# A change to a kernel

A Trainium2 kernel in Tile. Each change is traced through the code before it is run; then its result is given, and at the end why.

## The inputs

From the reference program:

~~~python
D_MODEL = 1024
BATCH = 1
SEQ = 128
DEPTH = 1
DEC_BATCH = 1
DEC_SEQ = 512
PAST_LEN = 128
GRID_W = 64
D_MIX = D_MODEL
M_HEADS = 4
M_HEAD_DIM = 128
M_WIDTH = M_HEADS * M_HEAD_DIM
M_CHUNK = 64
A_HEADS = 8
A_NOPE = 64
A_ROPE = 32
A_QK = A_NOPE + A_ROPE
A_VDIM = 64
A_WIDTH = A_HEADS * A_VDIM
Q_LORA = 384
KV_LORA = 256
ROPE_BASE = 10000.0
D_FF = 4 * D_MODEL
EPS = 1e-6
Q_BLOCK = 128
IN_SIZES = (M_WIDTH, M_WIDTH, M_WIDTH, M_WIDTH, 4 * M_HEADS, Q_LORA, KV_LORA, A_ROPE)
N_IN = 4 * M_WIDTH + 4 * M_HEADS + Q_LORA + KV_LORA + A_ROPE
kernel_name = "hymba_mlstm_mla_prefix_diffusion_step"
_drawn_inputs = setup_inputs
def setup_inputs(seed: int = 0) -> dict:
    key = jax.random.key(seed)
    ks = jax.random.split(key, 32)
    f32 = jnp.float32
    def nrm(k, shape, s):
        return s * jax.random.normal(k, shape, f32)
    L = DEPTH
    i_bias = nrm(ks[20], (L, 2, 1, M_HEADS), 0.1)
    f_bias = jnp.linspace(3.0, 6.0, M_HEADS, dtype=f32) + nrm(ks[21], (L, 2, 1, M_HEADS), 0.1)
    return {
        "x_prompt": nrm(ks[0], (BATCH, SEQ, D_MODEL), 1.0),
        "x_sample": nrm(ks[1], (DEC_BATCH, DEC_SEQ, D_MODEL), 1.0),
        "cache_mla_ckv": nrm(ks[2], (DEC_BATCH, L, PAST_LEN, KV_LORA), 1.0),
        "cache_mla_krope": nrm(ks[3], (DEC_BATCH, L, PAST_LEN, A_ROPE), 1.0),
        "state_mlstm_C": nrm(ks[4], (DEC_BATCH, L, 2, M_HEADS, M_HEAD_DIM, M_HEAD_DIM), 0.05),
        "state_mlstm_n": nrm(ks[5], (DEC_BATCH, L, 2, M_HEADS, M_HEAD_DIM), 0.5),
        "state_mlstm_m": jax.random.uniform(ks[6], (DEC_BATCH, L, 2, M_HEADS), f32, -1.0, 2.0),
        "c": nrm(ks[7], (DEC_BATCH, D_MODEL), 1.0),
        "c_ctx": nrm(ks[8], (D_MODEL,), 1.0),
        "norm1_g": 1.0 + nrm(ks[9], (L, D_MODEL), 0.02),
        "norm2_g": 1.0 + nrm(ks[10], (L, D_MODEL), 0.02),
        "w_ada": nrm(ks[11], (L, D_MODEL, 6 * D_MODEL), 0.5 * D_MODEL ** -0.5),
        "b_ada": nrm(ks[12], (L, 6 * D_MODEL), 0.02),
        "w_in": nrm(ks[13], (L, D_MODEL, N_IN), D_MODEL ** -0.5),
        "mlstm_gate_b": jnp.concatenate([i_bias, f_bias], axis=2).reshape(L, 4 * M_HEADS),
        "mlstm_norm_g": 1.0 + nrm(ks[14], (L, M_WIDTH), 0.02),
        "q_lora_g": 1.0 + nrm(ks[15], (L, Q_LORA), 0.02),
        "kv_lora_g": 1.0 + nrm(ks[16], (L, KV_LORA), 0.02),
        "w_q_up": nrm(ks[17], (L, Q_LORA, A_HEADS * A_QK), Q_LORA ** -0.5),
        "w_kv_up": nrm(ks[18], (L, KV_LORA, A_HEADS * (A_NOPE + A_VDIM)), KV_LORA ** -0.5),
        "q_head_g": 1.0 + nrm(ks[19], (L, A_QK), 0.02),
        "k_head_g": 1.0 + nrm(ks[22], (L, A_QK), 0.02),
        "w_out": nrm(ks[23], (L, D_MIX, D_MODEL), D_MIX ** -0.5),
        "w_mlp_up": nrm(ks[24], (L, D_MODEL, D_FF), D_MODEL ** -0.5),
        "w_mlp_down": nrm(ks[25], (L, D_FF, D_MODEL), D_FF ** -0.5),
    }
def setup_inputs(seed=0):
    import zlib
    import numpy as np
    out = dict(_drawn_inputs(seed))
    spreads = {}
    factors = {'cache_mla_ckv': 8.0,
     'cache_mla_krope': 8.0,
     'state_mlstm_C': 8.0,
     'state_mlstm_n': 4.006,
     'state_mlstm_m': 5.195,
     'norm2_g': 7.005,
     'mlstm_norm_g': 8.0,
     'q_lora_g': 8.0,
     'kv_lora_g': 2.755,
     'q_head_g': 8.0,
     'k_head_g': 8.0}
    for name, (base, spread) in spreads.items():
        noise = np.random.default_rng([zlib.crc32(name.encode()), seed]).standard_normal(out[name].shape)
        drawn = base * np.exp(spread * noise) if base else spread * noise
        out[name] = jnp.asarray(drawn.astype(out[name].dtype))
    for name, factor in factors.items():
        out[name] = (out[name] * factor).astype(out[name].dtype)
    return out
~~~

## The kernel

This version passes the check below. Parts that the changes do not touch are left out, as marked.

~~~python
from contextlib import ExitStack
import numpy as np
import concourse.bass as bass
import concourse.tile as tile
from concourse import mybir
from concourse.masks import make_identity
from concourse._compat import with_exitstack
F32 = mybir.dt.float32
F32R = mybir.dt.float32r
I32 = mybir.dt.int32
AF = mybir.ActivationFunctionType
ALU = mybir.AluOpType
AX = mybir.AxisListType
PSUM = bass.MemoryType.PSUM
DRAM = bass.MemoryType.DRAM
P = 128
D = 1024
KT = D // P
TL = 512
TC = 128
T = TL + TC
HT = T // 2
NT = T // P
MH = 4
AH = 8
NOPE = 64
ROPE = 32
QK = NOPE + ROPE
VD = 64
QL = 384
KL = 256
FF = 4096
EPS = 1e-6
NEG = -1e30
UNIT = 2580
KVC = KL + ROPE + 16
VC = P + 1
NG = 8
ORD = "xxxxaawaawaawaaw"
SW = HT + 2
ORDER = ("M1", "M6", "M7", "M5", "M2", "M4", "M3")
ORDER0 = ("M1", "M5", "M2", "M6", "M7", "M4", "M3")
PRE = 4
LATER = ORDER[PRE:]
@with_exitstack
def hybrid_layer(ctx: ExitStack, tc: tile.TileContext, d, o):
    nc = tc.nc
    V, S, G, PE = nc.vector, nc.scalar, nc.gpsimd, nc.tensor
    const = ctx.enter_context(tc.tile_pool(name="const", bufs=1))
    upool = ctx.enter_context(tc.tile_pool(name="upool", bufs=8))
    stp = ctx.enter_context(tc.tile_pool(name="stp", bufs=2))
    whp = ctx.enter_context(tc.tile_pool(name="whp", bufs=3))
    wlp = ctx.enter_context(tc.tile_pool(name="wlp", bufs=3))
    php = ctx.enter_context(tc.tile_pool(name="php", bufs=2))
    wwp = ctx.enter_context(tc.tile_pool(name="wwp", bufs=3))
    mqp = ctx.enter_context(tc.tile_pool(name="mqp", bufs=2))
    tp = ctx.enter_context(tc.tile_pool(name="tp", bufs=7))
    sp = ctx.enter_context(tc.tile_pool(name="sp", bufs=2))
    psd = ctx.enter_context(tc.tile_pool(name="psd", bufs=2, space=PSUM))
    pss = ctx.enter_context(tc.tile_pool(name="pss", bufs=4, space=PSUM))
    drp = ctx.enter_context(tc.tile_pool(name="drp", bufs=1, space=DRAM))
    S.preload_act_table_set("exp_and_others")
    def U(name, dt=F32):
        return upool.tile([P, UNIT], dt, tag="u", name=name)
    def U2(pool, name, dt=F32):
        return pool.tile([P, 8 * SW], dt, tag="u2", name=name)
    def view(t, off, *shape):
        n = int(np.prod(shape))
        v = t[:, off:off + n]
        if len(shape) == 1:
            return v
        names = "abcd"[:len(shape)]
        return v.rearrange("p (%s) -> p %s" % (" ".join(names), " ".join(names)), **dict(zip(names, shape)))
    def Tt(name, dt=F32, n=T):
        t = tp.tile([P, 646], dt, tag="t", name=name)
        return t[:, :n]
    def Pp(name, dt=F32, n=T):
        return tp.tile([P, 646], dt, tag="pp", name=name, bufs=2)[:, :n]
    def sm(name, shape, dt=F32, bufs=2):
        return sp.tile(shape, dt, tag=name, name=name, bufs=bufs)
    def psD(name):
        return psd.tile([P, 1024], F32, tag="d", name=name)
    def psS(name):
        return pss.tile([P, 512], F32, tag="s", name=name)
    def f(ap):
        return ap.bitcast(F32)
    def split(hi, lo, src, eng=V):
        S.copy(hi, src)
        return eng.tensor_tensor(out=lo, in0=src, in1=f(hi), op=ALU.subtract)
    chunks = []
    def add(key, ap):
        chunks.append((key, ap))
    for i in range(4):
        add(("mv", i), d["w_mv"][:, 2 * i:2 * i + 2].rearrange("p a b -> p (a b)"))
    for i, n in enumerate((3, 3, 2)):
        add(("kv", i), d["w_kv"][:, i * 3:i * 3 + n].rearrange("p a b -> p (a b)"))
    ada_order = [(nb, q) for nb in (4, 5, 8, 9, 6, 7, 10, 11) for q in range(2)]
    ada_it = iter(ada_order)
    def add_ada(n):
        for _ in range(n):
            nb, q = next(ada_it)
            add(("ada", nb, q), d["w_ada"][nb, q])
    for i in range(4):
        add(("ql", i), d["w_ql"][:, 2 * i:2 * i + 2].rearrange("p a b -> p (a b)"))
        add_ada(2)
    for h in range(MH):
        for w in range(3):
            add(("qko", h, w), d["w_qko"][h * 3 + w])
    for hf in range(2):
        add(("kup", hf), d["w_kup"][hf].rearrange("p a b -> p (a b)"))
    for hf in range(2):
        add(("qup", hf, 0), d["w_qup"][hf, :, 0:2].rearrange("p a b -> p (a b)"))
        add(("qup", hf, 1), d["w_qup"][hf, :, 2:3].rearrange("p a b -> p (a b)"))
        add_ada(4)
    for m in range(KT):
        add(("out", m), d["w_out"][m])
    def add_up(p, names):
        if names is not LATER:
            add(("pair", p), d["w_up"][p])
        for name in names:
            add(("up", p, name), None)
    add_up(0, ORDER0)
    for g in range(NG):
        add_up(2 * g + 1, ORDER)
        if g < NG - 1:
            add_up(2 * g + 2, ORDER[:PRE])
        for m in range(KT // 2):
            add(("down", g, m), d["w_down"][g, m])
        if g < NG - 1:
            add_up(2 * g + 2, LATER)
    state = dict(dma=0, spl=0, get=0, x=0)
    staged, ready = {}, {}
    def wdma(upto):
        while state["dma"] < min(upto, len(chunks)):
            i = state["dma"]
            key, ap = chunks[i]
            n = ap.shape[-1]
            if key[0] == "ada":
                t = U2(php, f"st{i}")
                nc.sync.dma_start(out=t[:, :n], in_=ap)
                ready[i] = t
                state["dma"] += 1
                continue
            t = stp.tile([P, 1024], F32, tag="st", name=f"st{i}")
# ... lines 145 to 147 left out
    def wsplit(upto):
        while state["spl"] < min(upto, len(chunks)):
# ... lines 150 to 155 left out
            hi = whp.tile([P, 1024], F32R, tag="wh", name=f"wh{i}")
            lo = wlp.tile([P, 1024], F32R, tag="wl", name=f"wl{i}")
            split(hi[:, :n], lo[:, :n], t[:, :n], G if i < 2 else V)
            ready[i] = (hi, lo)
            state["spl"] += 1
    def wget(key, ahead=3):
        i = state["get"]
        assert chunks[i][0] == key, (chunks[i][0], key)
        wsplit(i + 1)
        wdma(i + 4)
        wsplit(i + ahead)
        state["get"] += 1
        return ready.pop(i)
    live = dict(wh=0, wl=0, st=0, sp=1)
    wsrc = {}
    def plain(p):
        return p == 1 or p > 0 and p % 2 == 0
    def half_sum(p, name, a, b, op):
        t = wwp.tile([P, 512], F32, tag="W", name=f"{name}_{p}")
        G.tensor_tensor(out=t, in0=a, in1=b, op=op)
        wsrc[p][name] = t
    def stage():
# ... lines 178 to 182 left out
        if key[0] == "pair":
# ... lines 184 to 190 left out
            else:
# ... lines 192 to 194 left out
                x, y = (stp.tile([P, 1024], F32, tag="st", name=f"st{i}{k}") for k in range(2))
# ... lines 196 to 198 left out
        else:
# ... lines 200 to 202 left out
            t = stp.tile([P, 1024], F32, tag="st", name=f"st{i}")
# ... lines 204 to 207 left out
    def cut():
# ... lines 209 to 212 left out
        if key[0] == "up":
# ... lines 214 to 219 left out
            A = wsrc[p]
# ... lines 221 to 229 left out
            u = pool.tile([P, 1024], F32R, tag=tag, name=f"wu{i}")
# ... lines 231 to 241 left out
        else:
# ... lines 243 to 247 left out
            hi = whp.tile([P, 1024], F32R, tag="wh", name=f"wh{i}")
            lo = wlp.tile([P, 1024], F32R, tag="wl", name=f"wl{i}")
# ... lines 250 to 254 left out
        return True
    def wnext(key):
        if "par" not in live:
            live["par"] = 0
            live["st"] = len(staged)
            live[state["get"] - 1] = ("wh", "wl")
            for i in range(state["get"] - 1, state["spl"]):
                live[i] = ("wh", "wl")
                live["wh"] += 1
                live["wl"] += 1
        for tag in live.pop(state["get"] - 1, ()):
            live[tag] -= 1
        while True:
            moved = state["dma"] < len(chunks) and stage()
            moved = (state["spl"] < len(chunks) and cut()) or moved
            if not moved:
                break
        i = state["get"]
        while chunks[i][0][0] == "pair":
            i += 1
        assert chunks[i][0] == key, (chunks[i][0], key)
        state["get"] = i + 1
        return ready.pop(i)
    ident = const.tile([P, P], F32, name="ident")
    make_identity(nc, ident)
    ones = const.tile([P, P], F32, name="ones")
    V.memset(ones, 1.0)
    mean_col = const.tile([P, 2], F32, name="mean_col")
    V.memset(mean_col, 1.0 / D)
    mhalf = const.tile([P, 1], F32, name="mhalf")
    V.memset(mhalf, -0.5)
    small = const.tile([P, 98], F32, name="small")
# ... lines 287 to 304 left out
    mask = const.tile([P, 2, P], F32, name="mask")
    G.dma_start(out=mask, in_=d["mask"])
    def rsqrt(out, src):
        n = src.shape[-1]
        G.tensor_tensor(out=out, in0=src, in1=mhalf.broadcast_to([P, n]), op=ALU.pow)
    def rsqrt_v(y, x):
        n = x.shape[-1]
        t = sm("nwt", [P, 24], bufs=1)[:, :n]
        V.tensor_scalar(out=y.bitcast(I32), in0=x.bitcast(I32), scalar1=-0.5, scalar2=float(0x5F3759DF), op0=ALU.mult, op1=ALU.add)
        V.tensor_scalar(out=x, in0=x, scalar1=-0.5, scalar2=None, op0=ALU.mult)
        for _ in range(3):
            V.tensor_tensor(out=t, in0=y, in1=y, op=ALU.mult)
            V.tensor_tensor(out=t, in0=t, in1=x, op=ALU.mult)
            V.scalar_tensor_tensor(out=y, in0=t, scalar=1.5, in1=y, op0=ALU.add, op1=ALU.mult)
    th = sm("cth", [P, 16], bufs=1)
    S.activation(out=th, in_=cond, func=AF.Tanh, scale=0.5)
    sil = const.tile([P, 16], F32, name="sil")
    sz = const.tile([P, KT, 32], F32, name="sz")
    V.memset(sz, 0.0)
    V.scalar_tensor_tensor(out=sil, in0=th, scalar=1.0, in1=cond, op0=ALU.add, op1=ALU.mult)
    V.tensor_scalar(out=sz[:, :, 0:2], in0=sil.rearrange("p (k c) -> p k c", c=2), scalar1=0.5, scalar2=None, op0=ALU.mult)
    modT = const.tile([P, 48, 2], F32, name="modT")
    def strips(ps, n, q, w):
        for j in range(4):
            k, c = j // 2, slice((j % 2) * n, (j % 2) * n + n)
            PE.matmul(ps[32 * j:32 * j + 32, 0:n], lhsT=sz[:, 2 * q + k, :], rhs=w[:, k, c], start=q == 0, stop=q == 3, tile_position=(0, 32 * j))
    def mod_cols(n, c0, step, ps):
        rows, pt = Tt(f"m4{c0}", n=n), ps[:, 256:512]
        S.copy(rows, ps[:, 0:n])
        nb = n // P
        for m in range(nb):
            PE.matmul(pt[:, m * 4:m * 4 + 4], lhsT=rows[:, m * P:(m + 1) * P], rhs=small[:, 94:98], start=True, stop=True)
        for k in range(2):
            c = slice(c0 + k * step, c0 + k * step + nb)
            V.tensor_tensor(out=modT[:, c, :], in0=pt[:, 0:4 * nb].rearrange("p (m n c) -> p m n c", n=2, c=2)[:, :, k],
                            in1=bada[:, c].unsqueeze(2).broadcast_to([P, nb, 2]), op=ALU.add)
    fps = {}
    def ada_first(g, q0=0, q1=4):
        if q0 == 0:
            fps[g] = psS(f"ada{g}")
        for q in range(q0, q1):
            strips(fps[g], 256, q, adu[2 * g + q // 2][:, 2 * (q % 2):2 * (q % 2) + 2])
        if q1 == 4:
            mod_cols(256, 2 * g, 8, fps[g])
    ada_key = iter(ada_order)
    ada_ps = {}
    def ada_steps(n):
        for _ in range(n):
            nb, q = next(ada_key)
            if q == 0:
                ada_ps[0] = psS(f"ada{nb}")
            w = view(wget(("ada", nb, q)), 0, 2, 2, 512)
            for k in range(2):
                strips(ada_ps[0], 256, 2 * q + k, w[:, k])
            if q == 1:
                mod_cols(256, 4 * nb, 2, ada_ps[0])
    def rstd_bc(pc, name):
        ms = sm("ms", [P, NT], bufs=1)
        V.tensor_scalar(out=ms, in0=pc[:, 0:2 * NT].rearrange("p (a b) -> p a b", b=2)[:, :, 0], scalar1=EPS, scalar2=None, op0=ALU.add)
        rs = sm("rs", [P, NT], bufs=1)
        rsqrt_v(rs, ms)
        pbs = [psS(name + "_pb0"), psS(name + "_pb1")]
        dst = [pbs[0][:, i * P:(i + 1) * P] for i in range(4)] + [pbs[1][:, 0:P]]
        for i in range(NT):
            PE.matmul(dst[i], lhsT=rs[:, i:i + 1].broadcast_to([P, P]), rhs=ident, start=True, stop=True)
        return pbs[0], pbs[1][:, 0:P]
    def xk(k):
        return x3[k // 4][:, k % 4, :]
    pc = psS("n1_pc")
    accx = Tt("accx")
    for k in range(KT):
        sq = accx if k == 0 else Tt(f"sqx{k}")
        S.activation(out=sq, in_=xk(k), func=AF.Square)
# ... lines 378 to 384 left out
    acol1 = const.tile([P, KT, 2], F32, name="acol1")
    hh = [U("hh0", F32R), U("hh1", F32R)]
    hl = [U("hl0", F32R), U("hl1", F32R)]
    def kview(us):
        return [view(us[k // 4], (k % 4) * T, T) for k in range(KT)]
    HH, HL = kview(hh), kview(hl)
    for g in range(4):
# ... lines 392 to 399 left out
        V.tensor_scalar(out=acol1[:, c2], in0=modT[:, 8 + 2 * g:10 + 2 * g, :], scalar1=1.0, scalar2=None, op0=ALU.add)
        V.tensor_tensor(out=acol1[:, c2], in0=acol1[:, c2], in1=n1g[:, c2].unsqueeze(2).broadcast_to([P, 2, 2]), op=ALU.mult)
# ... lines 402 to 407 left out
    def mm3(out, lh, ll, rh, rl, start, stop):
        PE.matmul(out, lhsT=lh, rhs=rh, start=start, stop=False)
        PE.matmul(out, lhsT=lh, rhs=rl, start=False, stop=False)
        PE.matmul(out, lhsT=ll, rhs=rh, start=False, stop=stop)
# ... lines 412 to 433 left out
        V.tensor_copy(out=mv32[:, i, :, 0:P], in_=ps_mv[i].rearrange("p (a b) -> p a b", a=MH))
# ... lines 435 to 437 left out
    krn = const.tile([P, 6, ROPE], F32, name="krn")
    G.dma_start(out=krn[:, 4, :], in_=d["krope"])
# ... lines 440 to 448 left out
        st = Tt(f"kvs{i}", n=KVC)
        V.tensor_copy(out=st, in_=ps_kv[i])
        S.activation(out=ckn[:, i, :], in_=ps_kv[i][:, 0:KL], func=AF.Square, accum_out=ss1[:, i:i + 1])
        kvs.append(st)
        V.tensor_copy(out=krn[:, kslot, :], in_=st[:, KL:KL + ROPE])
        V.tensor_copy(out=gi[:, i, :].rearrange("p (a b) -> p a b", a=2)[:, :, 0:4],
                      in_=st[:, KL + ROPE:KL + ROPE + 8].rearrange("p (a b) -> p a b", a=2))
        V.tensor_copy(out=gf[:, i, :].rearrange("p (a b) -> p a b", a=2)[:, :, 0:4],
                      in_=st[:, KL + ROPE + 8:KL + ROPE + 16].rearrange("p (a b) -> p a b", a=2))
    V.tensor_scalar(out=ss1, in0=ss1, scalar1=1.0 / KL, scalar2=EPS, op0=ALU.mult, op1=ALU.add)
    rsqrt(rr1, ss1)
    for i in range(NT):
        V.tensor_scalar(out=ckn[:, i, :], in0=kvs[i][:, 0:KL], scalar1=rr1[:, i:i + 1], scalar2=None, op0=ALU.mult)
    G.dma_start(out=o["krope"], in_=krn[:, 5, :])
# ... lines 463 to 468 left out
    R = [view(ru, k * T, T)[0:64] for k in range(4)] + [view(ru2, k * T, T)[0:64] for k in range(4)]
# ... lines 470 to 473 left out
    V.scalar_tensor_tensor(out=r_l, in0=r_f, scalar=-1.0, in1=r_f, op0=ALU.mult, op1=ALU.max)
    S.activation(out=r_l, in_=r_l, func=AF.Exp, scale=-1.0)
    S.activation(out=r_l, in_=r_l, func=AF.Ln, bias=1.0)
    V.scalar_tensor_tensor(out=r_l, in0=r_f, scalar=0.0, in1=r_l, op0=ALU.min, op1=ALU.subtract)
    def scan(dst, src, op, init_l, init_c):
        for dr in range(2):
            p_ = slice(32 * dr, 32 * dr + 32)
            st = 1 if dr == 0 else -1
            for c0, c1, init in ((0, TL, init_l), (TL, T, init_c)):
                dv, sv = dst[p_, c0:c1], src[p_, c0:c1]
                if dr:
                    dv, sv = dv[:, ::-1], sv[:, ::-1]
                iv = init if isinstance(init, float) else init[p_, 0:1]
                V.tensor_tensor_scan(out=dv, data0=sv, data1=sv, initial=iv, op0=op, op1=ALU.bypass)
    scan(r_b, r_l, ALU.add, 0.0, 0.0)
    V.tensor_tensor(out=r_a, in0=r_i, in1=r_b, op=ALU.subtract)
    scan(r_ng, r_a, ALU.max, m0, 0.0)
    V.tensor_tensor(out=r_m, in0=r_b, in1=r_ng, op=ALU.add)
    S.activation(out=r_w[:, 0:TL], in_=r_ng[:, 0:TL], func=AF.Exp, scale=-1.0, bias=m0)
    V.tensor_scalar(out=r_ng, in0=r_ng, scalar1=-1.0, scalar2=None, op0=ALU.mult)
    r_e = r_f
    S.activation(out=r_e, in_=r_m, func=AF.Exp, scale=-1.0)
    G.dma_start(out=o["m"][0], in_=r_m[0:4, T - 1:T])
    G.dma_start(out=o["m"][1], in_=r_m[32:36, TL:TL + 1])
    ngd = drp.tile([8, T], F32, name="ngd")
    G.dma_start(out=ngd[0:4], in_=r_ng[0:4, :])
    G.dma_start(out=ngd[4:8], in_=r_ng[32:36, :])
    cols = const.tile([P, 3, NT, 2, 4], F32, name="cols")
# ... lines 502 to 506 left out
        V.tensor_copy(out=cols[:, ci, 0:nt].rearrange("p t d h -> p (t d) h"),
                      in_=pc[:, 0:nt * 64].rearrange("p (t b) -> p t b", b=32)[:, :, 0:4])
    a_col, e_col, w_col = cols[:, 0], cols[:, 1], cols[:, 2]
    late = Pp("late", n=512)
    G.dma_start(out=late, in_=d["late"])
    hg, rope = view(late, 0, 2, QK), view(late, 192, 2, NT, ROPE)
    cg = const.tile([P, 2, NT, ROPE], F32, name="cg")
    sg_ = const.tile([P, 2, NT, ROPE], F32, name="sg_")
    for w in range(2):
        g_ = hg[:, w, NOPE:QK].unsqueeze(1).broadcast_to([P, NT, ROPE])
        V.tensor_tensor(out=cg[:, w], in0=rope[:, 0], in1=g_, op=ALU.mult)
        gs = hg[:, w, NOPE:QK].rearrange("p (a b) -> p a b", a=2)[:, ::-1, :]
        V.tensor_tensor(out=sg_[:, w].rearrange("p t (a b) -> p t a b", a=2), in0=rope[:, 1].rearrange("p t (a b) -> p t a b", a=2),
                        in1=gs.unsqueeze(1).broadcast_to([P, NT, 2, 16]), op=ALU.mult)
# ... lines 521 to 526 left out
        V.tensor_copy(out=qln[:, i, :], in_=ps_ql[i])
    V.tensor_scalar(out=ss2, in0=ss2, scalar1=1.0 / QL, scalar2=EPS, op0=ALU.mult, op1=ALU.add)
    rsqrt(rr2, ss2)
    for i in range(NT):
        V.tensor_scalar(out=qln[:, i, :], in0=qln[:, i, :], scalar1=rr2[:, i:i + 1], scalar2=None, op0=ALU.mult)
    mix = [U("mix0")]
    mix_m = view(mix[0], 0, MH, T)
    scale_k = float(P) ** -0.5
    def mmT(out, w, xh, xl, nk, k0=0, k1=None):
        hi, lo = w
        for k in range(k0, k1 or nk):
            c = slice(k * P, (k + 1) * P)
            for wt, xt in ((hi, xh), (hi, xl), (lo, xh)):
                for hf in range(2):
                    PE.matmul(out[:, hf * 512:hf * 512 + HT], lhsT=wt[:, c], rhs=xt[k][:, hf * HT:(hf + 1) * HT],
                              start=(k == 0 and xt is xh and wt is hi), stop=(k == nk - 1 and wt is lo))
    def two(ps):
        return ps.rearrange("p (a b) -> p a b", a=2)[:, :, 0:HT]
    def tw(t):
        return t.rearrange("p (a b) -> p a b", a=2)
# ... lines 547 to 556 left out
        ps = psD(f"mo{h}")
# ... lines 558 to 560 left out
        V.tensor_scalar(out=sg, in0=sg, scalar1=1.0, scalar2=0.5, op0=ALU.add, op1=ALU.mult)
        V.tensor_scalar(out=sg, in0=sg, scalar1=mng[:, h:h + 1], scalar2=None, op0=ALU.mult)
# ... lines 563 to 573 left out
        G.dma_start(out=c0[:, :, 0:128], in_=d["C0"][:, h].rearrange("e k v -> k e v"))
        G.dma_start(out=c0[:, :, 128:129], in_=d["n0"][:, h, :].unsqueeze(2))
# ... lines 576 to 579 left out
    def mlstm(h, hook=None):
        (qh, ql_, kh, kl_), sg, kc = hs.pop(h)
        nb_, ch, cl = pre.pop(h)
        pu = view(U2(php, f"p{h}"), 0, 2, 1280)
# ... lines 584 to 586 left out
        def blk(dr, j, i):
            if i == 4:
                return pc_[:, dr, :]
            s0 = off[dr][j] + (i - j if dr == 0 else i) * P
            return pu[:, dr, s0:s0 + P]
        def numer(dr, i):
            js = [4] if i == 4 else (list(range(i + 1)) if dr == 0 else list(range(i, 4)))
            ps = psS(f"n{h}{i}{dr}")[:, 0:VC]
            for j in js:
                PE.matmul(ps, lhsT=blk(dr, j, i), rhs=mv32[:, j, h, :], start=j == js[0], stop=j == js[-1])
            if i < 4:
                V.tensor_tensor(out=num[dr][:, i, :], in0=ps, in1=num[dr][:, i, :], op=ALU.add)
            else:
                S.copy(num[dr][:, i, :], ps)
        wc = sm("wc", [P, 2], bufs=2)
        for j in (4, 0, 1, 2, 3):
# ... lines 603 to 611 left out
            for dr in range(2):
                a_ = a_col[:, j, dr, h:h + 1]
                W = wwp.tile([P, 512], F32, tag="W", name=f"W{h}{j}{dr}")
# ... lines 615 to 643 left out
    def context(h, kc, wc):
        pk = psS(f"pk{h}")[:, 0:P]
        PE.transpose(out=pk, in_=kc, identity=ident)
        kw = view(wwp.tile([P, 512], F32, tag="W", name=f"kw{h}"), 0, 2, P)
# ... lines 648 to 654 left out
        G.dma_start(out=o["C"][:, h].rearrange("e k v -> k e v"), in_=co[:, :, 0:128])
        G.dma_start(out=o["n"][:, h, :].unsqueeze(2), in_=co[:, :, 128:129])
# ... lines 657 to 661 left out
        V.tensor_tensor(out=den, in0=den, in1=e_col[:, :, :, h], op=ALU.max)
        V.reciprocal(out=den, in_=den)
# ... lines 664 to 672 left out
        V.tensor_scalar(out=ss, in0=ss, scalar1=1.0 / P, scalar2=EPS, op0=ALU.mult, op1=ALU.add)
# ... lines 674 to 679 left out
        V.tensor_tensor(out=mix_m[:, h, 0:TL], in0=pt, in1=sg[:, 0:TL], op=ALU.mult)
        V.tensor_tensor(out=mix_m[:, h, TL:T], in0=pk[:, 0:P], in1=sg[:, TL:T], op=ALU.mult)
# ... lines 682 to 696 left out
        G.dma_start(out=o["ckv"][k], in_=tmp[:, TL:T])
# ... lines 698 to 702 left out
    krr = const.tile([P, 6, ROPE], F32, name="krr")
    tmp_r = view(Pp("tmp_r"), 0, 6, ROPE)
    ssr = const.tile([P, 6], F32, name="ssr")
    V.tensor_tensor(out=krr[:, 0:5], in0=krn[:, 0:5], in1=cg[:, 1], op=ALU.mult)
    V.tensor_tensor(out=krr[:, 5:6], in0=krn[:, 5:6], in1=cg[:, 1, 4:5], op=ALU.mult)
    V.tensor_tensor(out=tmp_r[:, 0:4].rearrange("p t (a b) -> p t a b", a=2),
                    in0=krn[:, 0:4].rearrange("p t (a b) -> p t a b", a=2)[:, :, ::-1, :],
                    in1=sg_[:, 1, 0:4].rearrange("p t (a b) -> p t a b", a=2), op=ALU.mult)
    V.tensor_tensor(out=krr[:, 0:4], in0=krr[:, 0:4], in1=tmp_r[:, 0:4], op=ALU.add)
# ... lines 712 to 714 left out
    vctx = const.tile([P, 2, 4, VD], F32, name="vctx")
    identr = sm("kc", [P, P], F32R)
    V.tensor_copy(out=identr, in_=ident)
    for hf in range(2):
# ... lines 719 to 746 left out
        kn_u.append(kn)
        v_u.append(vv)
    qthu, qtlu = U2(mqp, "qth", F32R), U2(mqp, "qtl", F32R)
    qth, qtl = view(qthu, 0, 3, T), view(qtlu, 0, 3, T)
    for k in range(3):
        pt = psD(f"qlt{k}")
        for i in range(NT):
            PE.transpose(out=pt[:, i * P:(i + 1) * P], in_=qln[:, i, k * P:(k + 1) * P], identity=ident)
        tmp = Pp(f"qlt_{k}")
        S.activation(out=tmp, in_=pt[:, 0:T], func=AF.Copy, scale=qlg[:, k:k + 1])
        split(qth[:, k, :], qtl[:, k, :], tmp)
    for hf in range(2):
        qu = U(f"qn{hf}")
        qn = view(qu, 0, NT, 4, QK)
        w0, w1 = wget(("qup", hf, 0), 3 if hf == 0 else 2), wget(("qup", hf, 1), 3 if hf == 0 else 5)
        ssq = sm("ssq", [P, NT, 4], bufs=1)
        for i in range(NT):
            ps = (psS if i % 2 else psD)(f"qu{hf}{i}")
            for k in range(3):
                hi, lo = w0 if k < 2 else w1
# ... lines 767 to 772 left out
            S.copy(qn[:, i, :, 0:NOPE], p4[:, :, 0:NOPE])
            V.tensor_tensor(out=qn[:, i, :, NOPE:QK], in0=p4[:, :, NOPE:QK], in1=cg[:, 0, i:i + 1, :].broadcast_to([P, 4, ROPE]), op=ALU.mult)
            if i < 4:
                rt = view(Pp(f"rt{hf}{i}"), 0, 4, ROPE)
                V.tensor_tensor(out=rt.rearrange("p h (a b) -> p h a b", a=2),
                                in0=p4[:, :, NOPE:QK].rearrange("p h (a b) -> p h a b", a=2)[:, :, ::-1, :],
                                in1=sg_[:, 0, i:i + 1, :].rearrange("p t (a b) -> p t a b", a=2).broadcast_to([P, 4, 2, 16]), op=ALU.mult)
                V.tensor_tensor(out=qn[:, i, :, NOPE:QK], in0=qn[:, i, :, NOPE:QK], in1=rt, op=ALU.add)
        V.tensor_scalar(out=ssq, in0=ssq, scalar1=1.0 / QK, scalar2=EPS, op0=ALU.mult, op1=ALU.add)
        rqt = sm("rqt", [P, NT, 4], bufs=1)
        rsqrt_v(rqt.rearrange("p a b -> p (a b)"), ssq.rearrange("p a b -> p (a b)"))
        V.tensor_scalar(out=rqt, in0=rqt, scalar1=float(QK) ** -0.5, scalar2=None, op0=ALU.mult)
        for i in range(NT):
            G.tensor_tensor(out=qn[:, i], in0=qn[:, i], in1=rqt[:, i, :].unsqueeze(2).broadcast_to([P, 4, QK]), op=ALU.mult)
        qn_u.append(qn)
        ada_steps(4)
    mix.append(U("mix1"))
    mix_a = view(mix[1], 0, 4, T)
    prep, negm, cden, punit, tot, pacc = {}, {}, {}, {}, {}, {}
    def evac(ps, hi, lo, g):
        S.activation(out=hi, in_=ps, func=AF.Copy, scale=g)
        V.scalar_tensor_tensor(out=lo, in0=ps, scalar=g, in1=f(hi), op0=ALU.mult, op1=ALU.subtract)
    def head_q(h):
        hf, hh_ = divmod(h, 4)
        u = U2(mqp, f"qk{h}", F32R)
        prep[h] = [view(u, o_, n) for o_, n in ((0, TL), (TL, TL), (2 * TL, T), (2 * TL + T, T))]
        u = wwp.tile([P, 512], F32, tag="W", name=f"qkc{h}")
        prep[h] += [u[:, 0:P], u[:, P:2 * P]]
        qh, ql_, kh, kl_, qc, kc = prep[h]
        G.memset(f(kh)[QK:QK + 1], 1.0)
        pt = psD(f"Tq{h}")
        for i in range(NT):
            PE.transpose(out=pt[0:QK, i * P:(i + 1) * P], in_=qn_u[hf][:, i, hh_, :], identity=ident)
        evac(pt[0:QK, 0:TL], qh[0:QK], ql_[0:QK], hgc[:, 0:1])
        S.activation(out=qc[0:QK], in_=pt[0:QK, TL:T], func=AF.Copy, scale=hgc[:, 0:1])
    def head_k(h):
        hf, hh_ = divmod(h, 4)
        qh, ql_, kh, kl_, qc, kc = prep[h]
        pt = psD(f"Tk{h}")
        for i in range(6):
            PE.transpose(out=pt[0:QK, i * P:(i + 1) * P], in_=kn_u[hf][:, i, hh_, :], identity=ident)
        evac(pt[0:QK, 0:T], kh[0:QK], kl_[0:QK], hgc[:, 1:2])
        S.activation(out=kc[0:QK], in_=pt[0:QK, T:T + P], func=AF.Copy, scale=hgc[:, 1:2])
    def row_max(h, i):
        qh, ql_, kh, kl_, qc, kc = prep[h]
        if i == 0:
            negm[h] = sm("nm", [P, 4], F32R)
        ps = psD(f"mx{h}{i}")
        for hf in range(2):
            PE.matmul(ps[:, hf * 512:hf * 512 + HT], lhsT=qh[0:QK, i * P:(i + 1) * P], rhs=kh[0:QK, hf * HT:(hf + 1) * HT], start=True, stop=True)
        V.tensor_reduce(out=negm[h][:, i:i + 1], in_=two(ps), axis=AX.XY, op=ALU.max, negate=True)
    def max_row(h):
        nm = negm.pop(h)
        ps = psS(f"mr{h}")
        for i in range(4):
            PE.matmul(ps[0:1, i * P:(i + 1) * P], lhsT=nm[:, i:i + 1], rhs=identr, start=True, stop=True)
        S.copy(prep[h][0][QK:QK + 1], ps[0:1])
    def self_scores(h):
        qc, kc = prep[h][4:6]
        ps = psS(f"cs{h}")[:, 0:P]
        PE.matmul(ps, lhsT=qc[0:QK], rhs=kc[0:QK], start=True, stop=True)
        mx = sm("mx", [P, 1])
        V.tensor_reduce(out=mx, in_=ps, axis=AX.X, op=ALU.max, negate=True)
        cden[h] = sm("cd", [P, 1], bufs=3)
        pc_ = view(wwp.tile([P, 512], F32, tag="W", name=f"pc{h}"), 0, 2, P)
        S.activation(out=pc_[:, 0], in_=ps, func=AF.Exp, bias=mx, accum_out=cden[h])
        return pc_
    def self_out(h, pc_):
        hf, hh_ = divmod(h, 4)
        ps = psS(f"co{h}")
        PE.transpose(out=ps[:, 0:P], in_=pc_[:, 0], identity=ident)
        S.copy(pc_[:, 1], ps[:, 0:P])
        PE.matmul(ps[0:VD, P:2 * P], lhsT=vctx[:, hf, hh_, :], rhs=pc_[:, 1], start=True, stop=True)
        b = (h % 2) * VD
        S.copy(mix_a[b:b + VD, h // 2, TL:T], ps[0:VD, P:2 * P])
    def weights(h, j):
        qh, ql_, kh, kl_, qc, kc = prep[h]
        ps = psS(f"st{h}{j}")
        c = slice(j * P, (j + 1) * P)
        PE.matmul(ps, lhsT=kh[0:QK + 1, c], rhs=qh[0:QK + 1], start=True, stop=False)
        PE.matmul(ps, lhsT=kh[0:QK, c], rhs=ql_[0:QK], start=False, stop=False)
        PE.matmul(ps, lhsT=kl_[0:QK, c], rhs=qh[0:QK], start=False, stop=True)
        pj = Tt(f"p{h}{j}", n=TL)
        exp_ = S.activation(out=pj, in_=ps, func=AF.Exp)
        if h % 2:
            if j in (0, 2):
                u2s[j // 2] = view(U2(php, f"pu{h}{j}", F32R), 0, 5, TL)
            hi, lo = (u2s[j // 2][:, 2 * (j % 2) + k] for k in range(2)) if j < 4 else (u2s[k][:, 4] for k in range(2))
        else:
            pool, tag = ((whp, "wh"), (wlp, "wl"))[(5 * (h // 2) + j) % 2]
            u = pool.tile([P, 1024], F32R, tag=tag, name=f"pu{h}{j}")
            hi, lo = u[:, 0:TL], u[:, TL:2 * TL]
        punit[h, j] = hi, lo
        lo_ = split(hi, lo, pj)
        if j == 0:
            tot[h] = pj
        else:
            if j == 1:
                first, tot[h] = tot[h], Pp(f"tot{h}", n=TL)
            else:
                first = tot[h]
            G.tensor_tensor(out=tot[h], in0=first, in1=pj, op=ALU.add)
        return exp_, lo_
    def values(h, j):
        hf, hh_ = divmod(h, 4)
# ... lines 878 to 880 left out
        for k, w in enumerate((hi, lo)):
            PE.matmul(pacc[h], lhsT=v_u[hf][:, j, hh_, :], rhs=w, start=j == 0 and k == 0, stop=j == 4 and k == 1)
        if j == 4:
            ps = pacc.pop(h)
            tmp = Tt(f"pvt{h}", n=TL)[0:VD]
            S.copy(tmp, ps[VD:P])
            b = (h % 2) * VD
            V.tensor_tensor(out=mix_a[b:b + VD, h // 2, 0:TL], in0=ps[0:VD], in1=tmp, op=ALU.add)
    rds, u2s = {}, {}
    def sums(h):
        ps = psS(f"su{h}")
        t = tot.pop(h)
        for i in range(4):
            PE.matmul(ps[:, 2 * i:2 * i + 2], lhsT=t[:, i * P:(i + 1) * P], rhs=ones[:, 0:2], start=True, stop=True)
        if h % 2 == 0:
            rds[h // 2] = sm("rd", [P, NT, 2])
        rd = rds[h // 2]
        V.reciprocal(out=rd[:, 0:4, h % 2], in_=ps[:, 0:8].rearrange("p (a b) -> p a b", b=2)[:, :, 0])
        V.reciprocal(out=rd[:, 4, h % 2:h % 2 + 1], in_=cden.pop(h))
    def normalise(p):
        rd = rds.pop(p)
        if p < AH // 2 - 1:
            pb = psD(f"rdb{p}")
            parts = ((pb, 0, NT),)
        else:
            parts = ((psS(f"rdb{p}"), 0, 4), (psS(f"rdc{p}"), 4, NT))
        for pb, i0, i1 in parts:
            for i in range(i0, i1):
                for k in range(2):
                    PE.matmul(pb[VD * k:VD * k + VD, (i - i0) * P:(i - i0 + 1) * P], lhsT=rd[:, i, k:k + 1].broadcast_to([P, VD]),
                              rhs=ident, start=True, stop=True, tile_position=(0, VD * k))
            c = slice(i0 * P, i1 * P)
            V.tensor_tensor(out=mix_a[:, p, c], in0=pb[:, 0:(i1 - i0) * P], in1=mix_a[:, p, c], op=ALU.mult)
    head_q(0)
    head_k(0)
    for i in range(4):
        row_max(0, i)
    max_row(0)
    pcs = {}
    mhu, mlu = [], []
    steps = [(h, j) for h in range(AH) for j in range(5)]
    MSP = ((4, 1), (4, 3), (5, 1), (5, 3))
    DV, DS, DN = 2, 3, 8
    for n in range(len(steps) + DN):
        if n < len(steps):
            h, j = steps[n]
            if h == 7 and j == 0:
                wsplit(state["get"] + 3)
            if (h, j) == (7, 2):
                w_first = wget(("out", 0))
                ps_first = psD("wo0")
                mmT(ps_first, w_first, kview(mhu * 2), kview(mlu * 2), KT, 0, 4)
            exp_, lo_ = weights(h, j)
            if (h, j) in MSP:
                k = MSP.index((h, j))
                if k == 0:
                    mhu.append(U("mh0", F32R))
                    mlu.append(U("ml0", F32R))
                with tc.issue_after(exp_.ins), tc.issue_after(lo_.ins):
                    split(view(mhu[0], k * T, T), view(mlu[0], k * T, T), mix_m[:, k, :])
            if h + 1 < AH:
                if j == 0:
                    head_q(h + 1)
                elif j == 1:
                    head_k(h + 1)
                elif j == 2:
                    row_max(h + 1, 0)
                    row_max(h + 1, 1)
                elif j == 3:
                    row_max(h + 1, 2)
                    row_max(h + 1, 3)
# ... lines 952 to 955 left out
            if j == 3:
                self_out(h, pcs.pop(h))
        if 0 <= n - DV < len(steps):
            values(*steps[n - DV])
        if 0 <= n - DS < len(steps) and steps[n - DS][1] == 4:
            sums(steps[n - DS][0])
        if 0 <= n - DN < len(steps):
            h, j = steps[n - DN]
            if j == 4 and h % 2:
                normalise(h // 2)
    mhu.append(U("mh1", F32R))
    mlu.append(U("ml1", F32R))
    MHv, MLv = kview(mhu), kview(mlu)
    for k in range(4, KT):
        split(MHv[k], MLv[k], mix_a[:, k % 4, :])
    xu2 = [U("xr0"), U("xr1")]
    xr = [view(xu2[k // 4], (k % 4) * T, T) for k in range(KT)]
    for k in range(2):
        nc.sync.dma_start(out=view(xu2[k], 0, 4, T), in_=d["x"][:, 4 * k:4 * k + 4])
    def gated(ps, m, gi_):
        c1 = TL - HT
        V.scalar_tensor_tensor(out=xr[m][:, 0:HT], in0=ps[:, 0:HT], scalar=modT[:, gi_ + m, 0:1], in1=xr[m][:, 0:HT], op0=ALU.mult, op1=ALU.add)
        V.scalar_tensor_tensor(out=xr[m][:, HT:TL], in0=ps[:, 512:512 + c1], scalar=modT[:, gi_ + m, 0:1], in1=xr[m][:, HT:TL], op0=ALU.mult, op1=ALU.add)
        V.scalar_tensor_tensor(out=xr[m][:, TL:T], in0=ps[:, 512 + c1:512 + HT], scalar=modT[:, gi_ + m, 1:2], in1=xr[m][:, TL:T], op0=ALU.mult, op1=ALU.add)
    acol2 = acol1
    V.tensor_scalar(out=acol2, in0=modT[:, 32:40, :], scalar1=1.0, scalar2=None, op0=ALU.add)
    V.tensor_tensor(out=acol2, in0=acol2, in1=n2g.unsqueeze(2).broadcast_to([P, KT, 2]), op=ALU.mult)
    opr = {}
    def operand(name, t):
        v = view(t, 0, 2, 4, SW)
        opr[name] = [v[:, 0, k] for k in range(4)], [v[:, 1, k] for k in range(4)]
    def oper(name, pool):
        operand(name, pool.tile([P, 8 * SW], F32R, tag="u2", name=name))
    def osplit(name, k, t):
        split(opr[name][0][k], opr[name][1][k], t)
    def gain(m):
        z = Tt(f"z{m}", n=2 * SW)
        V.tensor_scalar(out=z[:, 2:2 + TL], in0=xr[m][:, 0:TL], scalar1=acol2[:, m, 0:1], scalar2=None, op0=ALU.mult)
        V.tensor_scalar(out=z[:, 2 + TL:2 + T], in0=xr[m][:, TL:T], scalar1=acol2[:, m, 1:2], scalar2=None, op0=ALU.mult)
        G.tensor_copy(out=z[:, 0:2], in_=modT[:, 24 + m, :])
        G.memset(z[:, 2 + T:4 + T], 0.0)
        return z[:, 0:SW], z[:, SW:2 * SW]
    def less(eng, out, k, w, c0, c1, t):
        eng.scalar_tensor_tensor(out=out, in0=xr[k][:, c0:c1], scalar=acol2[:, k, w:w + 1], in1=t, op0=ALU.mult, op1=ALU.subtract)
    for name, pool in (("B11", php), ("T1", php), ("B21", mqp), ("T3", mqp)):
        oper(name, pool)
    operand("B22", U("B22", F32R))
    operand("T2", U("T2", F32R))
    accx = Tt("accx2")
    t4s = []
    for m in range(KT):
        if m == 0:
            ps = ps_first
            mmT(ps, w_first, MHv, MLv, KT, 4)
        else:
            ps = psD(f"wo{m}")
            mmT(ps, wnext(("out", m)), MHv, MLv, KT)
        gated(ps, m, 16)
        sq = accx if m == 0 else Tt(f"sqy{m}")
        S.activation(out=sq, in_=xr[m], func=AF.Square)
        if m:
            (V if m == KT - 1 else G).tensor_tensor(out=accx, in0=accx, in1=sq, op=ALU.add)
        z1, z2 = gain(m)
        if m < 4:
# ... lines 1020 to 1023 left out
        else:
            k = m - 4
            E = V if k == 3 else G
# ... lines 1027 to 1041 left out
            E.tensor_tensor(out=t4, in0=z1, in1=t2, op=ALU.subtract)
            t4s.append(t4)
    operand("T4", U("T4", F32R))
    for k in range(4):
        osplit("T4", k, t4s[k])
    live["sp"] = 0
    def sums2():
        pc = psS("n2_pc")
        for i in range(NT):
            PE.matmul(pc[:, 2 * i:2 * i + 2], lhsT=accx[:, i * P:(i + 1) * P], rhs=mean_col, start=True, stop=True)
        return pc
    def norm2(pc):
        rb = rstd_bc(pc, "n2")
        rbs = Tt("rbs")
        S.copy(rbs[:, 0:TL], rb[0])
        S.copy(rbs[:, TL:T], rb[1])
        return rbs
    right = dict(M1="B11", M2="B21", M3="B22", M4="T4", M5="T1", M6="T2", M7="T3")
    def product(p, name, big):
# ... lines 1061 to 1068 left out
        for k in range(4):
            c = slice(k * P, (k + 1) * P)
            for w, b in ((hi, bh), (hi, bl), (lo, bh)):
                PE.matmul(ps, lhsT=w[:, c], rhs=b[k], start=k == 0 and w is hi and b is bh, stop=k == 3 and w is lo)
        return ps
    spare = {}
    held = {}
    def up_pair(p, names):
        if p not in held:
            held[p] = [Tt(f"r{n}{p}", n=2 * SW) for n in "12"] + [Tt(f"u{p}", n=SW)]
        r1, r2, u = held[p]
        c11, c12, c21, c22 = r1[:, 0:SW], r1[:, SW:], r2[:, 0:SW], r2[:, SW:]
        plan = dict(M6=[(u, c11)], M7=[(c21, u)], M5=[(c12, u), (c22, c21)], M2=[(c11, c11)], M4=[(c21, c21)], M3=[(c12, c12)])
        def add(name, ps):
            for out, a in plan[name]:
                V.tensor_tensor(out=out, in0=a, in1=ps, op=ALU.add)
        for name in names:
            ps = product(p, name, p == 0)
            if name == "M1":
                S.copy(c11, ps)
            elif p == 0 and name == "M5":
                m5 = ps
            elif p == 0 and name == "M2":
                m2 = ps
            else:
                add(name, ps)
            if p == 0 and name == "M6":
                add("M2", m2)
            if p == 0 and name == "M7":
                add("M5", m5)
    def up_out(r, rbs, FH, FL):
        for n, hf in ((0, 0), (1, 1), (1, 0), (0, 1)):
            c = slice(hf * HT, (hf + 1) * HT)
            t = r[n][:, 2 + hf * HT:2 + (hf + 1) * HT]
            G.tensor_tensor(out=t, in0=t, in1=rbs[:, c], op=ALU.mult)
            for w, (c0, c1) in enumerate(((0, TL), (TL, T))):
                c0, c1 = max(c0 - hf * HT, 0), min(c1 - hf * HT, HT)
                if c1 > c0:
                    S.activation(out=t[:, c0:c1], in_=t[:, c0:c1], func=AF.Relu, bias=r[n][:, w:w + 1])
            S.activation(out=FH[n][:, c], in_=t, func=AF.Square)
            V.tensor_tensor(out=t, in0=t, in1=t, op=ALU.mult)
            V.tensor_tensor(out=FL[n][:, c], in0=t, in1=f(FH[n][:, c]), op=ALU.subtract)
    for g in range(NG):
        FH, FL = kview([U(f"fh{g}", F32R)] * 2), kview([U(f"fl{g}", F32R)] * 2)
        for i in range(2):
            p = 2 * g + i
            up_pair(p, LATER if i == 0 and g else ORDER if p else ORDER0)
            if p == 0:
                rbs = norm2(sums2())
            up_out(held.pop(p)[:2], rbs, FH[2 * i:2 * i + 2], FL[2 * i:2 * i + 2])
        if g < NG - 1:
            up_pair(2 * g + 2, ORDER[:PRE])
        for m2 in range(KT // 2):
            w = wnext(("down", g, m2))
            for m in (2 * m2, 2 * m2 + 1):
                ps = psD(f"dn{g}{m}")
                c = (m % 2) * 512
                mmT(ps, [t[:, c:c + 512] for t in w], FH, FL, 4)
                gated(ps, m, 40)
                if g == NG - 1:
                    S.dma_start(out=o["y"][m], in_=xr[m])
def _layout(i):
    c = np.ascontiguousarray
    L = 0
    a = {}
    xs = np.concatenate([i["x_sample"].reshape(TL, D), i["x_prompt"].reshape(TC, D)], 0)
    a["x"] = c(xs.T.reshape(KT, P, T).transpose(1, 0, 2))
    def col(v):
        return v.reshape(-1, P).T
# ... lines 1138 to 1155 left out
    colp = np.tile(np.arange(64, dtype=np.float32), TL // 64)
# ... lines 1157 to 1163 left out
    rope = rope.reshape(2, NT, P, ROPE).transpose(2, 0, 1, 3).reshape(P, -1)
    a["late"] = c(np.concatenate([np.broadcast_to(hg.reshape(1, -1), (P, 2 * QK)), rope], 1))
    s, t = np.arange(P)[:, None], np.arange(P)[None]
    a["mask"] = c(np.stack([np.where(s <= t, 0, NEG), np.where(s >= t, 0, NEG)], 1).astype(np.float32))
    def kxn(w):
        return w.reshape(-1, P, w.shape[-1]).transpose(1, 0, 2)
# ... lines 1170 to 1186 left out
    def tiles(w):
        return w.reshape(KT, P, -1, P).transpose(2, 1, 0, 3).reshape(-1, P, 1024)
# ... lines 1189 to 1193 left out
_OUTS = [("y", (KT, P, T)), ("ckv", (2, P, P)), ("krope", (P, ROPE)), ("C", (2, MH, P, P)), ("n", (P, MH, 2)), ("m", (2, MH, 1))]
def kernel(**inputs):
# ... lines 1196 to 1199 left out
    d = {k: nc.dram_tensor(f"in_{k}", v.shape, mybir.dt.from_np(v.dtype), kind="ExternalInput").ap() for k, v in arrays.items()}
    o = {k: nc.dram_tensor(f"out_{k}", s, F32, kind="ExternalOutput").ap() for k, s in _OUTS}
# ... lines 1202 to 1210 left out
~~~

## The check

Each version is built for the chip and then run in the instruction-level simulator with its race detector on. The run must end, and the outputs must be finite and agree with the reference within bounds. A version can fail by a data race, a semaphore race, a deadlock, NaN or inf, wrong values, a read of memory that it has not written, or a refusal by the build. The simulator fills memory that was never written with NaN and refuses most reads of bytes that still belong to an earlier tile. Tile gives a tile its slot at its first write; tiles of one tag take their slots in the order in which the code first writes them, while other ready work may be reordered; a deadlock over slots is found when the kernel is built. The race detector takes semaphore waits and drains, with what follows from them, as order. Queue order serves between TensorE's matmuls and transposes, except in the row-tile case below; on another engine it does not order a compute instruction's write after an earlier compute instruction's read, whatever the distance. It also counts as data races, when nothing orders them, two engines on one PSUM bank and 32-partition quadrant, reads included; two matmuls from different row tiles of one tiling mode into one bank and quadrant; and two Pool instructions in which different Q7 cores both read or both write the same 16 partitions, the cores being counted from each operand's start partition. A wait on an engine's compute instruction covers its earlier compute instructions. Most reads of SBUF or PSUM bytes last written under another tensor's name are refused, padding included.

## Change 1, to the kernel above

~~~diff
--- before.py
+++ after.py
@@ -41,6 +41,9 @@
 ORDER = ("M1", "M6", "M7", "M5", "M2", "M4", "M3")
 ORDER0 = ("M1", "M5", "M2", "M6", "M7", "M4", "M3")
 PRE = 4
+AHEAD = 2
+LAST = 1
+OUT_ORDER = (0, 4, 1, 5, 2, 6, 3, 7)
 LATER = ORDER[PRE:]
 @with_exitstack
 def hybrid_layer(ctx: ExitStack, tc: tile.TileContext, d, o):
@@ -111,21 +114,25 @@
     for hf in range(2):
         add(("qup", hf, 0), d["w_qup"][hf, :, 0:2].rearrange("p a b -> p (a b)"))
         add(("qup", hf, 1), d["w_qup"][hf, :, 2:3].rearrange("p a b -> p (a b)"))
-        add_ada(4)
-    for m in range(KT):
+        add_ada(0)
+    add_ada(8)
+    for m in OUT_ORDER:
         add(("out", m), d["w_out"][m])
     def add_up(p, names):
         if names is not LATER:
             add(("pair", p), d["w_up"][p])
         for name in names:
             add(("up", p, name), None)
+    def downs(g):
+        own = [(g, m) for m in range(KT // 2)]
+        return own[:-LAST] if g == NG - 2 else [(g - 1, m) for m in range(KT // 2 - LAST, KT // 2)] + own if g == NG - 1 else own
     add_up(0, ORDER0)
     for g in range(NG):
         add_up(2 * g + 1, ORDER)
         if g < NG - 1:
             add_up(2 * g + 2, ORDER[:PRE])
-        for m in range(KT // 2):
-            add(("down", g, m), d["w_down"][g, m])
+        for h, m in downs(g):
+            add(("down", h, m), d["w_down"][h, m])
         if g < NG - 1:
             add_up(2 * g + 2, LATER)
     state = dict(dma=0, spl=0, get=0, x=0)
@@ -348,12 +355,12 @@
             mod_cols(256, 2 * g, 8, fps[g])
     ada_key = iter(ada_order)
     ada_ps = {}
-    def ada_steps(n):
+    def ada_steps(n, ahead=3):
         for _ in range(n):
             nb, q = next(ada_key)
             if q == 0:
                 ada_ps[0] = psS(f"ada{nb}")
-            w = view(wget(("ada", nb, q)), 0, 2, 2, 512)
+            w = view(wget(("ada", nb, q), ahead), 0, 2, 2, 512)
             for k in range(2):
                 strips(ada_ps[0], 256, 2 * q + k, w[:, k])
             if q == 1:
@@ -785,7 +792,7 @@
         for i in range(NT):
             G.tensor_tensor(out=qn[:, i], in0=qn[:, i], in1=rqt[:, i, :].unsqueeze(2).broadcast_to([P, 4, QK]), op=ALU.mult)
         qn_u.append(qn)
-        ada_steps(4)
+        ada_steps(0)
     mix.append(U("mix1"))
     mix_a = view(mix[1], 0, 4, T)
     prep, negm, cden, punit, tot, pacc = {}, {}, {}, {}, {}, {}
@@ -854,14 +861,9 @@
         PE.matmul(ps, lhsT=kl_[0:QK, c], rhs=qh[0:QK], start=False, stop=True)
         pj = Tt(f"p{h}{j}", n=TL)
         exp_ = S.activation(out=pj, in_=ps, func=AF.Exp)
-        if h % 2:
-            if j in (0, 2):
-                u2s[j // 2] = view(U2(php, f"pu{h}{j}", F32R), 0, 5, TL)
-            hi, lo = (u2s[j // 2][:, 2 * (j % 2) + k] for k in range(2)) if j < 4 else (u2s[k][:, 4] for k in range(2))
-        else:
-            pool, tag = ((whp, "wh"), (wlp, "wl"))[(5 * (h // 2) + j) % 2]
-            u = pool.tile([P, 1024], F32R, tag=tag, name=f"pu{h}{j}")
-            hi, lo = u[:, 0:TL], u[:, TL:2 * TL]
+        pool, tag = ((whp, "wh"), (wlp, "wl"))[(5 * h + j) % 2]
+        u = pool.tile([P, 1024], F32R, tag=tag, name=f"pu{h}{j}")
+        hi, lo = u[:, 0:TL], u[:, TL:2 * TL]
         punit[h, j] = hi, lo
         lo_ = split(hi, lo, pj)
         if j == 0:
@@ -886,7 +888,7 @@
             S.copy(tmp, ps[VD:P])
             b = (h % 2) * VD
             V.tensor_tensor(out=mix_a[b:b + VD, h // 2, 0:TL], in0=ps[0:VD], in1=tmp, op=ALU.add)
-    rds, u2s = {}, {}
+    rds = {}
     def sums(h):
         ps = psS(f"su{h}")
         t = tot.pop(h)
@@ -919,6 +921,7 @@
     pcs = {}
     mhu, mlu = [], []
     steps = [(h, j) for h in range(AH) for j in range(5)]
+    ADA_AT = ((0, 2), (0, 4), (1, 2), (1, 4), (2, 2), (2, 4), (3, 2), (3, 4))
     MSP = ((4, 1), (4, 3), (5, 1), (5, 3))
     DV, DS, DN = 2, 3, 8
     for n in range(len(steps) + DN):
@@ -931,6 +934,8 @@
                 ps_first = psD("wo0")
                 mmT(ps_first, w_first, kview(mhu * 2), kview(mlu * 2), KT, 0, 4)
             exp_, lo_ = weights(h, j)
+            if (h, j) in ADA_AT:
+                ada_steps(ADA_AT.count((h, j)), 1)
             if (h, j) in MSP:
                 k = MSP.index((h, j))
                 if k == 0:
@@ -1003,7 +1008,7 @@
     operand("T2", U("T2", F32R))
     accx = Tt("accx2")
     t4s = []
-    for m in range(KT):
+    for m in OUT_ORDER:
         if m == 0:
             ps = ps_first
             mmT(ps, w_first, MHv, MLv, KT, 4)
@@ -1108,24 +1113,35 @@
             S.activation(out=FH[n][:, c], in_=t, func=AF.Square)
             V.tensor_tensor(out=t, in0=t, in1=t, op=ALU.mult)
             V.tensor_tensor(out=FL[n][:, c], in0=t, in1=f(FH[n][:, c]), op=ALU.subtract)
+    feats = {}
     for g in range(NG):
-        FH, FL = kview([U(f"fh{g}", F32R)] * 2), kview([U(f"fl{g}", F32R)] * 2)
+        if g < NG - 1:
+            feats[g] = kview([U(f"fh{g}", F32R)] * 2)[:4], kview([U(f"fl{g}", F32R)] * 2)[:4]
+        else:
+            feats[g] = [], []
+        FH, FL = feats[g]
         for i in range(2):
             p = 2 * g + i
-            up_pair(p, LATER if i == 0 and g else ORDER if p else ORDER0)
+            up_pair(p, LATER if i == 0 and g else ORDER0 if p == 0 else ORDER[AHEAD:] if p == 1 else ORDER)
             if p == 0:
+                up_pair(1, ORDER[:AHEAD])
                 rbs = norm2(sums2())
+            if g == NG - 1:
+                u = U("f0", F32R) if i == 0 else U2(php, "f1", F32R)
+                for k in range(2):
+                    FH.append(view(u, k * T, T))
+                    FL.append(view(u, (2 + k) * T, T))
             up_out(held.pop(p)[:2], rbs, FH[2 * i:2 * i + 2], FL[2 * i:2 * i + 2])
         if g < NG - 1:
             up_pair(2 * g + 2, ORDER[:PRE])
-        for m2 in range(KT // 2):
-            w = wnext(("down", g, m2))
+        for h, m2 in downs(g):
+            w = wnext(("down", h, m2))
             for m in (2 * m2, 2 * m2 + 1):
-                ps = psD(f"dn{g}{m}")
+                ps = psD(f"dn{h}{m}")
                 c = (m % 2) * 512
-                mmT(ps, [t[:, c:c + 512] for t in w], FH, FL, 4)
+                mmT(ps, [t[:, c:c + 512] for t in w], *feats[h], 4)
                 gated(ps, m, 40)
-                if g == NG - 1:
+                if h == NG - 1:
                     S.dma_start(out=o["y"][m], in_=xr[m])
 def _layout(i):
     c = np.ascontiguousarray
~~~

### Trace

1. Hunks in order.
- Constants: `AHEAD=2`, `LAST=1`, `OUT_ORDER`.
- Chunk list: the last eight ada chunks move after all four `qup` chunks; `out` follows `OUT_ORDER`; `downs(g)` moves one `down` chunk from g=6 to g=7.
- `ada_steps` gains `ahead`.
- `ada_steps(4)` becomes `ada_steps(0)` in the qup loop.
- `weights`: odd heads leave `php` (tag u2); every head now takes `pu` from `wh` or `wl` (3 slots each).
- `u2s` removed.
- `ADA_AT`: eight ada steps inside the attention loop, using psS and php.
- Out loop runs in `OUT_ORDER`.
- MLP: `feats`, pair 1 partly moved before `norm2`, `f0` in upool and `f1` in php, `downs`.

2. Does the chunk order match the gets? Ada: 4·2 = 8 early and 8 late, 16 = `len(ada_order)`. Gets: qup00, qup01, qup10, qup11, eight ada, out 0, then `wnext` for 4, 1, 5, 2, 6, 3, 7. The lists agree. Downs: g=6 gives (6,0..2), g=7 gives (6,3),(7,0..3). The adds between them are pair 14's LATER and pair 15, and `up_pair` asks for them in that order. The assertions hold.

3. Qup splits. Let i be qup00. `wget(qup00,3)` splits up to index i+2 (qup10). `wget(qup01,3)` runs `wsplit(i+4)` and splits qup11. Four tiles (00, 01, 10, 11) want three `wh` slots before the matmuls of qup00 appear in the code. Does this lock? The first write of qup11's hi is held until qup00 is released. That release needs only the hf=0 matmuls and their PSUM evacuation, which use qln data and psS/psD, and none of these needs qup11. Other ready work may pass the held copy, so there is no cycle here.

4. The same question for ada: `wdma(i+4)` asks for up to four php tiles with two slots. From the third late chunk on, each release is the `strips` matmuls of an earlier ada chunk, which depend on that chunk's load, `sz` and a psS slot; the first two take the slots of the mLSTM's `p2` and `p3`, released by the `numer` matmuls. The odd-head `pu` tiles are gone from php, so nothing of the attention stands between them. It closes.

5. State of the split counter before head 7. `wget(qup11,5)` moves `spl` past the fourth late ada chunk. Each later `ada_steps(...,1)` calls `wsplit(i+1)` twice, so after the last, at (3,4), `spl` = a+1 with a the last ada index, and `get` = a+1. `wdma(a+4)` has issued DMAs for a+1, a+2, a+3: out 0, out 4, out 1. No out weight is split yet. Some lines of `wsplit` are left out; its allocations `whp.tile(... tag="wh")` and `wlp.tile(... tag="wl")` and the counter are printed.

6. Heads 0 to 6: `pool, tag = ((whp, "wh"), (wlp, "wl"))[(5 * h + j) % 2]` alternates per step. `values` reads two steps later, so steps n, n-1, n-2 are live: at most two tiles in one pool of three. A first step (0,0) takes wh, a middle step (3,0) has 15%2=1, wl. These run.

7. Step (7,0), n=35. Before `weights`, the code runs `wsplit(state["get"] + 3)`, that is up to a+4, so it splits out 0, out 4 and out 1: three tiles in `wh` and three in `wl`. Then `weights(7,0)` takes its `pu` from index 35%2 = 1, tag `wl`. In the order of tag `wl` the sequence is lo(out 0), lo(out 4), lo(out 1), pu70. With `bufs=3`, pu70 needs one of the three out tiles released.

8. When can an out tile be released? Out 0: `mmT(ps_first, w_first, ..., KT, 0, 4)` at (7,2) reads k=0..3, but the same `w_first` is read again by `mmT(ps, w_first, MHv, MLv, KT, 4)` for k=4..7. Out 4 and out 1 are read by `mmT(ps, wnext(("out", m)), MHv, MLv, KT)` over all eight k. All three therefore read MHv[7], written by `split(MHv[k], MLv[k], mix_a[:, k % 4, :])`, whose source is `mix_a[:, 3]`. Rows 64 to 127 of that slice come from `values(7, 4)`, which adds the accumulation of head 7, whose first matmul reads `punit[7, 0]`, which is pu70.

9. So pu70 waits for an out tile, and each out tile waits for pu70. Could pu70 be written before the out splits? Tiles of one tag are first written in code order, and the `wsplit` call stands above `weights`. Could an older tile's slot serve? All earlier `pu` tiles are released, but there are only three slots and the three out tiles take exactly those. The `wh` pool is caught the same way by pu71, 36%2 = 0. Nothing in the timing alters this.

10. Why the earlier form avoids it: head 7 is odd, and its hi/lo pieces lived in `php` through `u2s`. Three out weights in `wh`/`wl` then left nothing of head 7 waiting on those pools. The diff moves the odd heads but leaves the `wsplit` at (7,0).

11. Remaining places. Out order: k=m-4 always follows m=k, `t4s` fills as 0..3, and 7 remains last for V's addition. The branch body is left out in part. The accumulator `accx` starts at m=0.

12. Tags in the MLP: `f0` makes xr0, xr1, B22, T2, T4, fh6, fl6, f0 = 8 of 8 slots. `f1` needs B11 or T1 free, and both have their last read in pair 15's products, before `up_out(15)`. Views end at 4·640 = 2560 of 2576 elements. Tag t with pair 1 started early: r1, r2, u of pair 0, r1 and u of pair 1, accx, rbs, at most 7 of 7; r2 of pair 1 comes after `sums2` frees accx. These close. `product`, `stage` and `cut` are partly left out.

13. The queue and slot questions of steps 3, 4 and 12 close, each by a release that does not depend on the waiting tile. Step 9 does not close: it is a circular wait over `wl` slots, certain on every schedule, and it should be found when Tile assigns slots at build. The forecast is a deadlock, met before any value can be compared.

Verdict before the run: it deadlocks (chance of passing: 4 in 100).

### Result

The version deadlocked.

~~~text
DeadlockException: Deadlock detected!
Tile pu71_4206 (needed by I-4207, InstTensorCopy from kernel.py::91) is waiting for a slot of tag 'wh' of pool 'whp' (bufs=3); all of that tag's slots are held by wh45_4177, wh46_4181, wh47_4185.
Tile pu70_4195 (needed by I-4196, InstTensorCopy from kernel.py::91) is waiting for a slot of tag 'wl' of pool 'wlp' (bufs=3); all of that tag's slots are held by wl45_4178, wl46_4182, wl47_4186.
Tile st50_4409 (needed by I-4410, InstDMACopy from kernel.py::211) is waiting for a slot of tag 'st' of pool 'stp' (bufs=2); all of that tag's slots are held by st48_4223, st49_4403.
Tile wo1_4486 (needed by I-4493, InstMatmult from kernel.py::548) is waiting for a slot of tag 'd' of pool 'psd' (bufs=2); all of that tag's slots are held by wo0_4225, wo4_4402.
If the tiles on a line above must be live at the same time, raise bufs= for their tag or give some of them another tag.
  line 1218, in kernel: with tile.TileContext(nc, schedule_with_timeline_sim=True) as tc:
~~~

## Trying a fix

Steps 7 to 9 found it: `wh45`, `wh46`, `wh47` and `wl45`, `wl46`, `wl47` are out 0, 4 and 1, starving `pu71` and `pu70`. Until head 7's last `pu`, only out 0 may be split, including at `wget(("out", 0))`, whose default `ahead` is 3.

~~~diff
--- before.py
+++ after.py
@@ -929,7 +929,7 @@
             h, j = steps[n]
             if h == 7 and j == 0:
-                wsplit(state["get"] + 3)
+                wsplit(state["get"] + 1)
             if (h, j) == (7, 2):
-                w_first = wget(("out", 0))
+                w_first = wget(("out", 0), 1)
                 ps_first = psD("wo0")
                 mmT(ps_first, w_first, kview(mhu * 2), kview(mlu * 2), KT, 0, 4)
@@ -969,4 +969,5 @@
             if j == 4 and h % 2:
                 normalise(h // 2)
+    wsplit(state["get"] + 2)
     mhu.append(U("mh1", F32R))
     mlu.append(U("ml1", F32R))
~~~

Out 0 holds one slot of each pool and head 7's `pu` tiles rotate through the other two, each released by `values`. Out 4 and out 1 are split after the loop, so `wnext` meets the counters it met before. The risk is a second fault that the deadlock hid, in the staging of the MLP, the eight `u` slots or `f1` in `php`; those counts close, but `stage` and `cut` are partly unseen. Chance of passing: 76 in 100.

The patched version passed the check.

The check confirms the patch, on no chip so far. It cures the fault: the slots head 7 needs come free. It gives up the early split of out 4 and out 1, now after the loop; the rest of the change stays. "only out 0 may be split" is too strong: two out weights would leave one slot per pool, through which `pu` could still rotate. No run tried that, nor the three edits of the patch separately.

## Why change 1 failed

Two rules decide steps 7 to 9: by the check's own text, tiles of one tag are first written in code order, and Tile gives a slot again only after its holder's last use.

On a chip. The build stops while the instructions are being ordered, so no program exists and nothing reaches a chip.

The trace in hindsight. Steps 7 to 9 decided it, and the message and the patched version bear them out. One line of step 1 is false: "the last eight ada chunks move after all four `qup` chunks". Four of those already stood after both `qup` halves, so only four move. Nothing rested on it. Step 5 leaned on `wsplit`, partly left out; chunk 45 recounts to out 0 (4+3+12+12+2+4+8 = 45), and the holders confirm its counts. Steps 3, 4 and 12 are supported by the patched version, which leaves their code as the change wrote it and passes. No second fault showed.

To carry over. When a change moves tiles into a tag that prefetched tiles also use, list that tag's first writes in code order at the point where the prefetch fills every slot, and check that the holders' last readers do not all depend on the newly moved tile or on one of that tag first written after it.
